# A change to a kernel

A Trainium2 kernel in Tile for eight cores. Each change is traced through the code before it is run; then its result is given, and at the end why.

## The inputs

From the reference program:

~~~python
D_MODEL = 1024
BATCH = 1
SEQ = 1024
DEPTH = 1
HEAD_DIM = 64
N_FOX_HEADS = 8
N_SB_HEADS = 8
FOX_WIDTH = N_FOX_HEADS * HEAD_DIM
SB_WIDTH = N_SB_HEADS * HEAD_DIM
MIX_WIDTH = FOX_WIDTH + SB_WIDTH
IN_COLS = 3 * FOX_WIDTH + 3 * SB_WIDTH + N_FOX_HEADS
Q_BLOCK = 128
N_MEM = 256
N_MEM_HEADS = 4
MEM_HEAD_DIM = D_MODEL // N_MEM_HEADS
D_FF = ((8 * D_MODEL // 3 + 255) // 256) * 256
CONV_WIDTH = 3
EPS = 1e-6
kernel_name = "hybrid_fox_stickbreak_memxattn_convffn"
_drawn_inputs = setup_float32
def setup_float32(seed: int = 0) -> dict:
    key = jax.random.key(0)
    ks = jax.random.split(key, 24)
    f32 = jnp.float32
    def nrm(k, shape, fan_in):
        return jax.random.normal(k, shape, f32) * (fan_in ** -0.5)
    def gain(k, shape):
        return 1.0 + 0.02 * jax.random.normal(k, shape, f32)
    return {
        "x": jax.random.normal(ks[0], (BATCH, SEQ, D_MODEL), f32),
        "mem": jax.random.normal(ks[1], (BATCH, N_MEM, D_MODEL), f32),
        "attn_norm_g": gain(ks[2], (DEPTH, D_MODEL)),
        "w_in": nrm(ks[3], (DEPTH, D_MODEL, IN_COLS), D_MODEL),
        "b_forget": jnp.linspace(1.0, 6.0, N_FOX_HEADS, dtype=f32)[None, :]
                    + 0.1 * jax.random.normal(ks[4], (DEPTH, N_FOX_HEADS), f32),
        "fox_out_g": gain(ks[5], (DEPTH, FOX_WIDTH)),
        "sb_out_g": gain(ks[6], (DEPTH, SB_WIDTH)),
        "w_out": nrm(ks[7], (DEPTH, MIX_WIDTH, D_MODEL), MIX_WIDTH),
        "xattn_norm_g": gain(ks[8], (DEPTH, D_MODEL)),
        "mem_norm_g": gain(ks[9], (DEPTH, D_MODEL)),
        "w_mq": nrm(ks[10], (DEPTH, D_MODEL, D_MODEL), D_MODEL),
        "w_mkv": nrm(ks[11], (DEPTH, D_MODEL, 2 * D_MODEL), D_MODEL),
        "w_mo": nrm(ks[12], (DEPTH, D_MODEL, D_MODEL), D_MODEL),
        "ffn_norm_g": gain(ks[13], (DEPTH, D_MODEL)),
        "w_up": nrm(ks[14], (DEPTH, D_MODEL, 2 * D_FF), D_MODEL),
        "conv_w": nrm(ks[15], (DEPTH, CONV_WIDTH, 2 * D_FF), CONV_WIDTH),
        "conv_b": 0.02 * jax.random.normal(ks[16], (DEPTH, 2 * D_FF), f32),
        "w_down": nrm(ks[17], (DEPTH, D_FF, D_MODEL), D_FF),
        "final_norm_g": gain(ks[18], (D_MODEL,)),
    }
def setup_float32(seed=0):
    import zlib
    import numpy as np
    out = dict(_drawn_inputs(seed))
    spreads = {}
    factors = {'attn_norm_g': 2.669,
     'fox_out_g': 5.226,
     'sb_out_g': 5.088,
     'xattn_norm_g': 8.0,
     'mem_norm_g': 8.0,
     'ffn_norm_g': 4.772,
     'conv_b': 4.984,
     'final_norm_g': 2.903}
    for name, (base, spread) in spreads.items():
        noise = np.random.default_rng([zlib.crc32(name.encode()), seed]).standard_normal(out[name].shape)
        drawn = base * np.exp(spread * noise) if base else spread * noise
        out[name] = __import__('jax').numpy.asarray(drawn.astype(out[name].dtype))
    for name, factor in factors.items():
        out[name] = (out[name] * factor).astype(out[name].dtype)
    return out
def setup_inputs():
    return {k: jnp.asarray(v).astype(jnp.bfloat16) for k, v in setup_float32(0).items()}
~~~

## The kernel

This version passes the check below. Parts that the changes do not touch are left out, as marked.

~~~python
import numpy as np
import concourse.bass as bass
import concourse.tile as tile
from concourse import mybir
BF = mybir.dt.bfloat16
F32 = mybir.dt.float32
F16 = mybir.dt.float16
ACT = mybir.ActivationFunctionType
ALU = mybir.AluOpType
AX = mybir.AxisListType
RG = [list(range(8))]
EPS = 1e-6
NEG = -1.0e30
D = 1024
NF = 44
EIGHT = ("core_a", "core_b", "hbm")
HEAD = ("core_a", "core_b")
def input_shard_spec():
    return {
        "b_forget": (None, EIGHT),
        "mem": (None, "hbm", None),
        "w_mq": (None, None, HEAD),
        "w_mo": (None, HEAD, None),
    }
def kernel(tc, ins, outs):
# ... lines 26 to 42 left out
    with top:
        cst = top.enter_context(tc.tile_pool(name="cst", bufs=1))
        sml = top.enter_context(tc.tile_pool(name="sml", bufs=1))
        big = top.enter_context(tc.tile_pool(name="big", bufs=1))
        K = 1024
        WUP_AT = [0, 8, 16, 24, 48, 32, 40, 61, 69]
        WDN_AT = [77, 81, 85, 89, 93, 97, 101, 105, 109, 113, 117]
        gp = nc.gpsimd
        SYNC, NOSYNC = mybir.DependencyClass.Sync, mybir.DependencyClass.NoSync
        def after(inst, others, cls=NOSYNC):
            for o in others:
                tc.add_manual_dep(inst.ins, o.ins.name, mybir.DependencyInfo(cls, mybir.DependencyReason.DATA))
            return inst
        table = {"load": None, "used": []}
        def tables(name):
            ld = nc.scalar.preload_act_table_set(name)
            after(ld, table["used"] + ([table["load"]] if table["load"] else []))
            table["load"], table["used"] = ld, []
        def act(*a, **k):
            i_ = after(nc.scalar.activation(*a, **k), [table["load"]])
            table["used"].append(i_)
            return i_
        tables("sigmoid_and_others")
        bulk = []
        def bulk_load(**k):
            i_ = nc.sync.dma_start(**k)
            if len(bulk) >= 3:
                after(i_, [bulk[-3]], SYNC)
            bulk.append(i_)
        P1 = [[1, 128]]
        def const(name, dt, shape=(128, 128), pool=cst):
            return pool.tile(list(shape), dt, name=name)
        onesh = const("onesh", F16)
        gp.memset(onesh[:], 1.0)
        jh = const("jh", F16)
        gp.affine_select(out=jh[:], in_=onesh[:], pattern=P1, compare_op=ALU.is_equal, fill=0.0,
                         base=-127, channel_multiplier=1)
        identh = const("identh", F16)
        gp.affine_select(out=identh[:], in_=onesh[:], pattern=P1, compare_op=ALU.is_equal, fill=0.0,
                         base=0, channel_multiplier=-1)
        mhalf = const("mhalf", F32, (128, 1))
        nc.vector.memset(mhalf[:], -0.5)
        xown = sml.tile([128, D], BF, name="xown")
        xoT = sml.tile([128, 8, 128], BF, name="xoT")
        presb = sml.tile([128, 128], F32, name="presb")
        wout = big.tile([128, 8, D], BF, name="wout", offset=81 * K)
        a_all = big.tile([128, 8, 8, 128], F16, name="a_all", offset=97 * K)
        b_all = big.tile([128, 8, D], F16, name="b_all", offset=113 * K)
        oT = sml.tile([128, 8, 128], F16, name="oT")
        oTr = sml.tile([128, 8, 128], F16, name="oTr")
        gT = cst.tile([128, 84], F32, name="gT")
        cwT = cst.tile([128, 132], F32, name="cwT")
        gfin = cst.tile([128, D], BF, name="gfin")
        ab = ExitStack()
        pa = ab.enter_context(tc.tile_pool(name="pa", bufs=1))
        wk = ab.enter_context(tc.tile_pool(name="wk", bufs=2))
        psA = ab.enter_context(tc.tile_pool(name="psA", bufs=1, space=bass.MemoryType.PSUM))
        sel8 = pa.tile([8, 8, 128], F32, name="sel8")
        Es = []
        for n in range(2):
            E = pa.tile([128, D + 1], F32, name=f"E{n}")
            nc.vector.memset(E[:, 0:1], 1.0)
            Es.append(E)
        def tr_ps():
            return psA.tile([128, 8, 128], F16, name="trp", tag="tr", bufs=1)
        def mm_ps():
            return psA.tile([128, 512], F32, name="mmp", tag="mm", bufs=3)
        def s_ps():
            return psA.tile([128, D], F32, name="sp", tag="s", bufs=2)
        xs = big.tile([128, 8, D], BF, name="xs", offset=16 * K)
        xT = big.tile([128, 8, D], F16, name="xT", offset=32 * K)
        wi = big.tile([128, 8, 385], BF, name="wi", offset=48 * K)
        ncb = big.tile([128, D], F32, name="ncb", offset=56 * K + 512)
        g0 = pa.tile([8, 128], BF, name="g0")
        g1 = pa.tile([76, 128], BF, name="g1")
        g2 = pa.tile([88, 128], BF, name="g2")
        g3 = pa.tile([44, 128], BF, name="g3")
        def rows(ap):
            return ap.flatten().rearrange("(a b) -> a b", b=128)
        def load_x(t):
            nc.sync.dma_start(out=xs[:, t, :], in_=x[t * 128:(t + 1) * 128, :])
        def load_wi(slot, j):
            nc.sync.dma_start(out=wi[:, :, slot * 64:slot * 64 + 64],
                              in_=w_in[:, bass.ds(pid * 64 + 512 * j, 64)].rearrange("(k p) c -> p k c", p=128))
        nc.scalar.dma_start(out=g0[:], in_=rows(ins["attn_norm_g"][:, :]))
        bfg = sml.tile([128, 1], BF, name="bfg")
        nc.scalar.dma_start(out=bfg[:], in_=ins["b_forget"][:, :].broadcast_to([128, 1]))
        for t in range(4):
            load_x(t)
        for slot, j in ((0, 0), (1, 3), (2, 1), (3, 4)):
            load_wi(slot, j)
        for t in range(4, 8):
            load_x(t)
        load_wi(4, 5)
        load_wi(5, 2)
        nc.sync.dma_start(out=wi[:, :, 384:385], in_=w_in[:, bass.ds(pid + 3072, 1)].rearrange("(k p) c -> p k c", p=128))
        ms = pa.tile([128, D], BF, name="ms")
        wq = big.tile([128, 8, 256], BF, name="wq", offset=61 * K)
        wkv = big.tile([128, 8, 2, 256], BF, name="wkv", offset=65 * K)
        wo = big.tile([128, 2, D], BF, name="wo", offset=73 * K)
# ... lines 143 to 162 left out
        def load_up(c, pool):
            t_ = pool.tile([128, 8, 2, 256], BF, name=f"wup{c}", **({"offset": WUP_AT[c] * K} if c < 9 else {}))
            for g in range(2):
                bulk_load(out=t_[:, :, g, :],
                          in_=w_up[:, g * 2816 + c * 256:g * 2816 + c * 256 + 256].rearrange("(k p) c -> p k c", p=128))
            wup[c] = t_
        for c in range(2):
            load_up(c, big)
        gps = mm_ps()
        nc.tensor.matmul(gps[:, 0:8], g0[:], identh[0:8, 0:8], start=True, stop=True)
        g_attn = cst.tile([128, 8], F32, name="g_attn")
        nc.vector.tensor_scalar_mul(g_attn[:], gps[:, 0:8], 1.0 / 32)
        gab = g_attn[:].unsqueeze(2).to_broadcast([128, 8, 128])
        junk = wk.tile([128, D], BF, name="junk", tag="junk", bufs=1)
        rx = sml.tile([128, 8], F32, name="rx")
        def rstd32(src, name, dst):
            ss = sml.tile([128, 1], F32, name=name + "_s")
            se = sml.tile([128, 1], F32, name=name + "_e")
            nc.scalar.activation(junk[:], src, ACT.Square, scale=1.0 / 1024, accum_out=ss[:])
            nc.vector.tensor_scalar_add(se[:], ss[:], EPS / 1024)
            gp.tensor_tensor(dst, se[:], mhalf[:], ALU.pow)
        def x_tile(t):
            i = 7 - t
            r = rx[:, t:t + 1]
            rstd32(xs[:, t, :], f"x{t}", r)
            jr = wk.tile([128, 128], F16, name="jr", tag="jr", bufs=3)
            nc.vector.tensor_scalar_mul(jr[:], jh[:], r)
            tp = s_ps()
            for k in range(8):
                nc.tensor.matmul(tp[:, k * 128:(k + 1) * 128], xs[:, t, k * 128:(k + 1) * 128], jr[:], start=True, stop=True)
            nc.vector.tensor_tensor(xT[:, :, i * 128:(i + 1) * 128], tp[:].rearrange("p (k q) -> p k q", k=8), gab, ALU.mult)
        qT = pa.tile([128, D], F16, name="qT")
        kT = pa.tile([128, D], F16, name="kT")
        vv = pa.tile([128, 8, 129], F16, name="vv")
        nc.vector.memset(vv[:, :, 128:129], 1.0)
        bf32 = sml.tile([128, 1], F32, name="bf32")
        nc.vector.tensor_copy(bf32[:], bfg[:])
        tt = sml.tile([128, 8], F32, name="tt")
        def qk(half_, j):
            sl = slice(half_ * 512, half_ * 512 + 512)
            ps = mm_ps()
            for k in range(8):
                nc.tensor.matmul(ps[:], wi[:, k, j * 128:(j + 1) * 128], xT[:, k, sl], start=(k == 0), stop=(k == 7))
            if j == 0:
                nc.scalar.mul(qT[:, sl], ps[:], 0.125)
            else:
                nc.vector.tensor_copy(kT[:, sl], ps[:])
        def vproj(i):
            ps = mm_ps()
            for k in range(8):
                nc.tensor.matmul(ps[:, 0:129], xT[:, k, i * 128:(i + 1) * 128], wi[:, k, 256:385], start=(k == 0), stop=(k == 7))
            nc.scalar.activation(tt[:, 7 - i:8 - i], ps[:, 128:129], ACT.Identity, bias=bf32[:])
            nc.scalar.copy(vv[:, i, 0:128], ps[:, 0:128])
        negc = sml.tile([128, 8], F32, name="negc")
        def gates():
            ab_ = sml.tile([128, 8], F32, name="ab_")
            ex = sml.tile([128, 8], F32, name="ex")
            ln = sml.tile([128, 8], F32, name="ln")
            mn = sml.tile([128, 8], F32, name="mn")
            nlf = sml.tile([128, 8], F32, name="nlf")
            nc.scalar.activation(ab_[:], tt[:], ACT.Abs)
            act(ex[:], ab_[:], ACT.Exp, scale=-1.0)
            act(ln[:], ex[:], ACT.Ln, bias=1.0)
            gp.tensor_scalar_min(mn[:], tt[:], 0.0)
            gp.tensor_tensor(nlf[:], ln[:], mn[:], ALU.subtract)
            cps = mm_ps()
            nc.tensor.matmul(cps[:, 0:8], cumt[:], nlf[:], start=True, stop=False, skip_group_check=True)
            for t in range(7):
                nc.tensor.matmul(cps[:, t + 1:8], onesf[:], nlf[:, t:t + 1].to_broadcast([128, 7 - t]), start=False,
                                 stop=(t == 6), skip_group_check=True)
            nc.scalar.copy(negc[:], cps[:, 0:8])
            rps = mm_ps()
            nc.tensor.matmul(rps[0:8, 0:128], negc[:], identf[:], start=True, stop=True)
            crow = sml.tile([8, 128], F32, name="crow")
            nc.scalar.copy(crow[:], rps[0:8, 0:128])
            for h_ in (1, 0):
                bps = mm_ps()
                for q_ in range(4):
                    nc.tensor.matmul(bps[:, q_ * 128:(q_ + 1) * 128], sel8[:, 7 - (h_ * 4 + q_), :], crow[:], start=True, stop=True)
                nc.scalar.copy(ncb[:, h_ * 512:h_ * 512 + 512], bps[:])
        osb = pa.tile([128, 8, 128], F16, name="osb")
        def scores(i, lo, mask):
            n = D - i * 128
            zp = s_ps()
            for a in range(0, n, 512):
                e = min(n, a + 512)
                nc.tensor.matmul(zp[:, a:e], qT[lo:lo + 64, i * 128:(i + 1) * 128], kT[lo:lo + 64, i * 128 + a:i * 128 + e],
                                 start=True, stop=(a > 0), skip_group_check=True)
            nc.tensor.matmul(zp[:, 0:128], identh[:], mask[:], start=False, stop=True, skip_group_check=True)
            return zp, n
        keeps = {}
        KEEP_AT = {0: 16, 1: 20, 2: 24, 3: 27.5}
        def sb_keep(i):
            zp, n = scores(i, 64, mqks)
            if i in KEEP_AT:
                keep = big.tile([128, n], F32, name=f"keep{i}", offset=int(KEEP_AT[i] * K))
            else:
                keep = pa.tile([128, n], F32, name=f"keep{i}")
            act(keep[:], zp[:, 0:n], ACT.Sigmoid, scale=-1.0)
            keeps[i] = keep
        sas = {}
        def sb_scan(i):
            n = D - i * 128
            E = Es[i % 2]
            nc.vector.tensor_tensor_scan(E[:, 1:n + 1], keeps[i][:], keeps[i][:], 1.0, ALU.mult, ALU.bypass)
            a_ = wk.tile([128, D], F16, name="a_", tag="a_")
            gp.tensor_tensor(a_[:, 0:n], E[:, 0:n], E[:, 1:n + 1], ALU.subtract)
            sas[i] = a_
        def sb_pv(i):
            nb = 8 - i
            a_ = sas[i]
            tp = tr_ps()
            for j in range(nb):
                nc.tensor.transpose(tp[:, j, :], a_[:, j * 128:(j + 1) * 128], identh[:])
            aT = wk.tile([128, 8, 128], F16, name="aT", tag="aT")
            nc.scalar.copy(aT[:, 0:nb, :], tp[:, 0:nb, :])
            op = mm_ps()
            for j in range(nb):
                nc.tensor.matmul(op[:, 0:64], aT[:, j, :], vv[:, i + j, 0:64], start=(j == 0), stop=(j == nb - 1))
            nc.scalar.copy(osb[:, i, 64:128], op[:, 0:64])
        mx = sml.tile([128, 8], F32, name="mx")
        dm = pa.tile([128, 8, 128], BF, name="dm")
        def fox_max(i):
            sp, n = scores(i, 0, mqk)
            jk = wk.tile([128, D], BF, name="jk", tag="junk", bufs=1)
            nc.vector.tensor_tensor_reduce(jk[:, 0:n], sp[:, 0:n], ncb[:, i * 128:D], 1.0, -3.0e38, ALU.add, ALU.max,
                                           mx[:, i:i + 1])
            nc.vector.tensor_scalar(dm[:, i, :], identh[:], mx[:, i:i + 1], -1.0, ALU.mult, ALU.mult)
        def fox_half(half_):
            base = half_ * 4
            pts = {}
            for j in range(7, base - 1, -1):
                nq = min(4, j - base + 1)
                sp = mm_ps()
                nc.tensor.matmul(sp[:, 0:nq * 128], kT[0:64, j * 128:(j + 1) * 128],
                                 qT[0:64, base * 128:(base + nq) * 128], start=True, stop=False, skip_group_check=True)
                nc.tensor.matmul(sp[:, 0:nq * 128], onesb[:], dm[:, base:base + nq, :], start=False,
                                 stop=(j - base >= 4), skip_group_check=True)
                if j - base < 4:
                    q_ = j - base
                    nc.tensor.matmul(sp[:, q_ * 128:(q_ + 1) * 128], identh[:], mkq[:], start=False, stop=True,
                                     skip_group_check=True)
                pt = wk.tile([128, 512], F16, name="pt", tag="pt", bufs=8)
                act(pt[:, 0:nq * 128], sp[:, 0:nq * 128], ACT.Exp, bias=negc[:, 7 - j:8 - j])
                pts[j] = pt
            for q_ in range(4):
                i = base + q_
                op = mm_ps()
                for j in range(i, 8):
                    nc.tensor.matmul(op[:, 0:65], pts[j][:, q_ * 128:(q_ + 1) * 128], vv[:, j, 64:129],
                                     start=(j == i), stop=(j == 7))
                rd = wk.tile([128, 1], F32, name="rd", tag="rd")
                nc.vector.reciprocal(rd[:], op[:, 64:65])
                nc.scalar.activation(osb[:, i, 0:64], op[:, 0:64], ACT.Copy, scale=rd[:])
        def gains():
            gps = mm_ps()
            nc.tensor.matmul(gps[:, 0:76], g1[:], identh[0:76, 0:76], start=True, stop=True)
            nc.tensor.matmul(gps[:, 128:216], g2[:], identh[0:88, 0:88], start=True, stop=True)
            nc.tensor.matmul(gps[:, 256:300], g3[:], identh[0:44, 0:44], start=True, stop=True)
            nc.scalar.copy(gT[:, 8:84], gps[:, 0:76])
            nc.scalar.copy(cwT[:, 0:88], gps[:, 128:216])
            nc.scalar.copy(cwT[:, 88:132], gps[:, 256:300])
        g_x, g_mem, g_ffn, g_o = (gT[:, 8 * i:8 * i + 8] for i in range(1, 5))
        cbT = gT[:, 40:84]
        a_s = pa.tile([128, 8, 128], F16, name="a_s")
        b_s = pa.tile([128, D], F16, name="b_s")
        mT = pa.tile([128, 8, 128], F16, name="mT")
        def memory_norm():
            gm32 = sml.tile([128, 8], F32, name="gm32")
            nc.vector.tensor_scalar_mul(gm32[:], g_mem, 1.0 / 32)
            r = sml.tile([128, 1], F32, name="rmem")
            rstd32(ms[:], "mem", r[:])
            jr = wk.tile([128, 128], F16, name="jr", tag="jr", bufs=3)
            nc.vector.tensor_scalar_mul(jr[:], identh[:], r[:])
            tp = s_ps()
            for k in range(8):
                nc.tensor.matmul(tp[:, k * 128:(k + 1) * 128], ms[:, k * 128:(k + 1) * 128], jr[:], start=True, stop=True)
            nc.vector.tensor_tensor(mT[:], tp[:].rearrange("p (k q) -> p k q", k=8),
                                    gm32[:].unsqueeze(2).to_broadcast([128, 8, 128]), ALU.mult)
        def memory_fold():
            kvT = pa.tile([128, 2, 2, 128], F16, name="kvT")
            for j in range(2):
                ps = mm_ps()
                for c in range(2):
                    for k in range(8):
                        nc.tensor.matmul(ps[:, c * 128:(c + 1) * 128], wkv[:, k, j, c * 128:(c + 1) * 128], mT[:, k, :],
                                         start=(k == 0), stop=(k == 7))
                nc.scalar.copy(kvT[:, j, :, :], ps[:, 0:256])
            wqT = big.tile([128, 2, D], BF, name="wqT", offset=77 * K)
            for c in range(2):
                tp = s_ps()
                for k in range(8):
                    nc.tensor.matmul(tp[:, k * 128:(k + 1) * 128], wq[:, k, c * 128:(c + 1) * 128], identh[:], start=True, stop=True)
                if c:
                    nc.scalar.copy(wqT[:, c, :], tp[:])
                else:
                    nc.vector.tensor_copy(wqT[:, c, :], tp[:])
            gx16 = sml.tile([128, 8], F32, name="gx16")
            nc.vector.tensor_scalar_mul(gx16[:], g_x, 1.0 / 16)
            for hf in range(2):
                ps = mm_ps()
                for k4 in range(4):
                    k = hf * 4 + k4
                    for c in range(2):
                        nc.tensor.matmul(ps[:, k4 * 128:(k4 + 1) * 128], wqT[:, c, k * 128:(k + 1) * 128], kvT[:, 0, c, :],
                                         start=(c == 0), stop=(c == 1))
                nc.vector.tensor_tensor(a_s[:, hf * 4:hf * 4 + 4, :], ps[:].rearrange("p (k m) -> p k m", k=4),
                                        gx16[:, hf * 4:hf * 4 + 4].unsqueeze(2).to_broadcast([128, 4, 128]), ALU.mult)
            for hf in range(2):
                ps = mm_ps()
                for c in range(2):
                    nc.tensor.matmul(ps[:], kvT[:, 1, c, :], wo[:, c, hf * 512:hf * 512 + 512], start=(c == 0), stop=(c == 1))
                nc.scalar.copy(b_s[:, hf * 512:hf * 512 + 512], ps[:])
        def send_ab():
            with tc.collective(replica_groups=RG, shared_outs=[a_all[:], b_all[:]], sems=2) as cc:
                i0 = cc.remote_dma_broadcast_einops(a_all[:], a_s[:], remote_sem=cc.sems[0], repeat="R p k m -> S p R k m")
                i1 = cc.remote_dma_broadcast_einops(b_all[:], b_s[:], remote_sem=cc.sems[1], repeat="R p f -> S p R f")
                cc.wait_inc(cc.sems[0], i0, acquire=[a_all[:]])
                cc.wait_inc(cc.sems[1], i1, acquire=[b_all[:]])
        presi = sml.tile([128, 1], F32, name="presi")
        def own_rows():
            ro_ = sml.tile([128, 1], F32, name="ro_")
            pres = sml.tile([128, 1], F32, name="pres")
            gp.tensor_copy(ro_[:], rx[:, bass.ds(pid, 1)])
            nc.vector.tensor_scalar(pres[:], ro_[:], 1.0 / 32, 1.0, ALU.mult, ALU.min)
            nc.vector.reciprocal(presi[:], pres[:])
            dg = wk.tile([128, 128], F32, name="dg", tag="dg", bufs=2)
            nc.vector.tensor_scalar_mul(dg[:], identf[:], pres[:])
            ps = mm_ps()
            nc.tensor.matmul(ps[:, 0:128], onesf[:], dg[:], start=True, stop=True)
            nc.vector.tensor_copy(presb[:], ps[:, 0:128])
            tp = s_ps()
            for k in range(8):
                nc.tensor.matmul(tp[:, k * 128:(k + 1) * 128], xown[:, k * 128:(k + 1) * 128], identh[:], start=True, stop=True)
            nc.scalar.copy(xoT[:], tp[:].rearrange("p (k q) -> p k q", k=8))
        for t in range(4):
            x_tile(t)
        onesb = const("onesb", BF)
        nc.vector.memset(onesb[:], 1.0)
        onesf = const("onesf", F32)
        nc.vector.memset(onesf[:], 1.0)
        epsx = const("epsx", F32, (128, 1))
        nc.vector.memset(epsx[:], EPS / 1024)
        epsc = const("epsc", F32, (128, 1))
        nc.vector.memset(epsc[:], EPS)
# ... lines 408 to 413 left out
        mkq = const("mkq", BF)
        cumt = const("cumt", F32)
        gp.affine_select(out=mqks[:], in_=zb[:], pattern=P1, compare_op=ALU.is_gt,
                         fill=NEG, base=0, channel_multiplier=-1)
        gp.affine_select(out=cumt[:], in_=onesf[:], pattern=[[-1, 128]], compare_op=ALU.is_ge,
                         fill=0.0, base=0, channel_multiplier=1)
        gp.affine_select(out=mqk[:], in_=zb[:], pattern=P1, compare_op=ALU.is_ge,
                         fill=NEG, base=0, channel_multiplier=-1)
        gp.affine_select(out=mkq[:], in_=zb[:], pattern=[[-1, 128]], compare_op=ALU.is_ge,
                         fill=NEG, base=0, channel_multiplier=1)
        identf = const("identf", F32)
# ... lines 425 to 427 left out
        gp.memset(half[0:64, 0:64], 1.0 / 512)
        gp.memset(half[64:128, 64:128], 1.0 / 512)
        hm8 = const("hm8", F32, (128, 8))
        hm = const("hm", F32, (128, 1))
        gp.memset(hm8[:], 1.0)
        gp.memset(hm8[:, 0:1], 0.0)
        gp.tensor_copy(hm[:], hm8[:, bass.ds(pid, 1)])
        gp.affine_select(out=sel8[:], in_=onesf[0:8, :].unsqueeze(1).to_broadcast([8, 8, 128]), pattern=[[1, 8], [0, 128]],
                         compare_op=ALU.is_equal, fill=0.0, base=0, channel_multiplier=-1)
        qk(1, 0)
        x_tile(4)
        x_tile(5)
        qk(1, 1)
        x_tile(6)
        x_tile(7)
        for i in (7, 6, 5, 4):
            sb_keep(i)
        qk(0, 0)
        qk(0, 1)
        for i in range(7, -1, -1):
            vproj(i)
        for i in (7, 6, 5, 4):
            sb_scan(i)
        for i in (3, 2, 1, 0):
            sb_keep(i)
        tables("natural_log_exp_and_others")
        gates()
        gains()
        memory_norm()
        sb_scan(3)
        sb_pv(7)
        sb_pv(6)
        memory_fold()
        send_ab()
        for i in (7, 6, 5, 4):
            fox_max(i)
        sb_scan(2)
        sb_pv(5)
        fox_half(1)
        sb_pv(4)
        fox_max(3)
        sb_pv(3)
        fox_max(2)
        sb_scan(1)
        fox_max(1)
        sb_pv(2)
        fox_max(0)
        sb_scan(0)
        sb_pv(1)
        fox_half(0)
        sb_pv(0)
        own_rows()
        for hf in (1, 0):
            tp = tr_ps()
            for i in range(4 * hf, 4 * hf + 4):
                nc.tensor.transpose(tp[:, 7 - i, :], osb[:, i, :], jh[:])
            s_ = slice(4 * (1 - hf), 4 * (1 - hf) + 4)
            nc.vector.tensor_copy(oT[:, s_, :], tp[:, s_, :])
        with tc.collective(replica_groups=RG, shared_outs=[oTr[:]], sems=1) as cc:
            i0 = cc.remote_dma_broadcast_einops(oTr[:], oT[:], remote_sem=cc.sems[0], rearrange="R p S f -> S p R f")
            cc.wait_inc(cc.sems[0], i0, acquire=[oTr[:]])
        ab.close()
        wk = top.enter_context(tc.tile_pool(name="wk2", bufs=2))
        pc = top.enter_context(tc.tile_pool(name="pc", bufs=1, reuse_waits="tile"))
        for c in range(2, 9):
            load_up(c, big)
        for c in range(9, 11):
            load_up(c, pc)
        x1T = pc.tile([128, 8, 128], F32, name="x1T")
        x2T = pc.tile([128, 8, 128], F32, name="x2T")
        h3T = pc.tile([128, 8, 130], F16, name="h3T")
        mixT = pc.tile([128, 8, 128], F16, name="mixT")
        h2T = pc.tile([128, 8, 128], F16, name="h2T")
        hsnd = pc.tile([128, 16], F16, name="hsnd")
        hrcv = pc.tile([128, 8, 16], F16, name="hrcv")
        cx = ExitStack()
        psC = cx.enter_context(tc.tile_pool(name="psC", bufs=1, space=bass.MemoryType.PSUM))
        def half_ps():
            return psC.tile([128, 4, 128], F32, name="hp", tag="h", bufs=4)
        def stat_ps():
            return psC.tile([128, 128], F32, name="st", tag="st", bufs=2)
        def rstd_act(ps, n, name):
            l_ = wk.tile([128, n], F32, name=name + "_l")
            r_ = wk.tile([128, n], F32, name=name + "_r")
            act(l_[:], ps, ACT.Ln, bias=epsc[:])
            act(r_[:], l_[:], ACT.Exp, scale=-0.5)
            return r_
        H4 = (slice(0, 4), slice(4, 8))
        sq = wk.tile([128, 8, 128], BF, name="sq", tag="sq", bufs=2)
# ... lines 517 to 521 left out
        oTg = wk.tile([128, 8, 128], F32, name="oTg", tag="f4", bufs=2)
# ... lines 523 to 526 left out
        sq1 = wk.tile([128, 8, 128], BF, name="sq1", tag="sq", bufs=2)
# ... lines 528 to 540 left out
        scl = sml.tile([128, 1], F32, name="scl")
        nscl = sml.tile([128, 1], F32, name="nscl")
        nc.vector.tensor_tensor(scl[:], r1[:], presi[:], ALU.mult)
        nc.vector.tensor_scalar_mul(nscl[:], scl[:], -1.0)
        lps = [psC.tile([128, 512], F32, name="lp", tag="h", bufs=4) for _ in range(2)]
# ... lines 546 to 549 left out
        pn = wk.tile([128, 8, 128], F16, name="pn", tag="pn", bufs=1)
        mx4 = sml.tile([128, 4], F32, name="mx4")
        nm4 = sml.tile([128, 4], F32, name="nm4")
        den = sml.tile([128, 4], F32, name="den")
        rden = sml.tile([128, 4], F32, name="rden")
        pe = wk.tile([128, 4, 256], F16, name="pe", tag="pe", bufs=1)
        pT = wk.tile([128, 8, 128], F16, name="pT", tag="pT", bufs=1)
        tp = psC.tile([128, 8, 128], F16, name="tp2", tag="t", bufs=1)
        for hf in range(2):
# ... lines 559 to 572 left out
        sq2 = wk.tile([128, 8, 128], BF, name="sq2", tag="sq", bufs=2)
# ... lines 574 to 584 left out
        x2g = wk.tile([128, 8, 128], F32, name="x2g", tag="f4", bufs=2)
# ... lines 586 to 598 left out
        for c in range(11):
            t_ = big.tile([128, 2, D], BF, name=f"wdn{c}", offset=WDN_AT[c] * K)
# ... lines 601 to 604 left out
        psF = fx.enter_context(tc.tile_pool(name="psF", bufs=1, space=bass.MemoryType.PSUM))
        d0 = psF.tile([128, 512], F32, name="d0", tag="d0")
        d1 = psF.tile([128, 512], F32, name="d1", tag="d1")
# ... lines 608 to 611 left out
        def up_main(j, lo):
            u = psF.tile([128, 130], F32, name="u", tag="u", bufs=6)
            g, jj = divmod(j, 22)
            w = wup[jj // 2]
            for k in range(8):
                nc.tensor.matmul(u[:, lo:130], w[:, k, g, jj % 2 * 128:jj % 2 * 128 + 128], h3T[:, k, lo:130],
                                 start=(k == 0), stop=(k == 7))
            return u
        def up_halo(j, u):
            g, jj = divmod(j, 22)
            w = wup[jj // 2]
            for k in range(8):
                nc.tensor.matmul(u[:, 0:2], w[:, k, g, jj % 2 * 128:jj % 2 * 128 + 128], h3T[:, k, 0:2],
                                 start=(k == 0), stop=(k == 7))
        def conv(j, u):
            y0 = wk.tile([128, 128], F32, name="y0", tag="y0", bufs=3)
            nc.scalar.activation(y0[:], u[:, 2:130], ACT.Identity, bias=cbT[:, j:j + 1], scale=cwT[:, 88 + j:89 + j])
            y1 = wk.tile([128, 128], F32, name="y1", tag="y1", bufs=3)
            nc.vector.scalar_tensor_tensor(y1[:], u[:, 1:129], cwT[:, 44 + j:45 + j], y0[:], ALU.mult, ALU.add)
            y2 = wk.tile([128, 128], BF, name="y2", tag="y2", bufs=4)
            nc.vector.scalar_tensor_tensor(y2[:], u[:, 0:128], cwT[:, j:j + 1], y1[:], ALU.mult, ALU.add)
            return y2
        def down(j, act):
            for hf, dd in enumerate((d0, d1)):
                nc.tensor.matmul(dd[:], act[:], wdn[j // 2][:, j % 2, hf * 512:hf * 512 + 512], start=False, stop=(j == 21),
                                 skip_group_check=True)
        pend = []
        us = {}
        EARLY = 3
# ... lines 641 to 643 left out
        for j in range(22):
# ... lines 645 to 651 left out
            sg = wk.tile([128, 128], BF, name="sg", tag="sg")
            act(sg[:], ys[0][:], ACT.Silu)
            gv = wk.tile([128, 128], BF, name="gv", tag="gv", bufs=4)
# ... lines 655 to 660 left out
        y = pc.tile([128, D], BF, name="y")
        junk2 = wk.tile([128, 512], BF, name="junk2", tag="junk2", bufs=1)
        ss3 = sml.tile([128, 2], F32, name="ss3")
        for hf, dd in enumerate((d0, d1)):
            nc.scalar.activation(junk2[:], dd[:], ACT.Square, scale=1.0 / 32, accum_out=ss3[:, hf:hf + 1])
        v3 = sml.tile([128, 1], F32, name="v3")
        nc.vector.scalar_tensor_tensor(v3[:], ss3[:, 0:1], EPS, ss3[:, 1:2], ALU.add, ALU.add)
        r3 = sml.tile([128, 1], F32, name="r3")
        nc.gpsimd.tensor_tensor(r3[:], v3[:], mhalf[:], ALU.pow)
        for hf, dd in enumerate((d0, d1)):
            s_ = slice(hf * 512, hf * 512 + 512)
            nc.vector.scalar_tensor_tensor(y[:, s_], dd[:], r3[:], gfin[:, s_], ALU.mult, ALU.mult)
        yall = big.tile([128, 8, D], BF, name="yall", offset=0)
# ... lines 674 to 680 left out
~~~

## The check

Each version is built for the chip and then run in the instruction-level simulator with its race detector on. The run must end, and the outputs must be finite and agree with the reference within bounds. A version can fail by a data race, a semaphore race, a deadlock, NaN or inf, wrong values, a read of memory that it has not written, or a refusal by the build. The simulator fills memory that was never written with NaN and refuses most reads of bytes that still belong to an earlier tile. Tile gives a tile its slot at its first write; tiles of one tag take their slots in the order in which the code first writes them, while other ready work may be reordered; a deadlock over slots is found when the kernel is built.

## Change 1, to the kernel above

~~~diff
--- before.py
+++ after.py
@@ -112,7 +112,7 @@
         xs = big.tile([128, 8, D], BF, name="xs", offset=16 * K)
         xT = big.tile([128, 8, D], F16, name="xT", offset=32 * K)
         wi = big.tile([128, 8, 385], BF, name="wi", offset=48 * K)
-        ncb = big.tile([128, D], F32, name="ncb", offset=56 * K + 512)
+        wis = big.tile([128, 8, 385], F16, name="wis", offset=54 * K + 64)
         g0 = pa.tile([8, 128], BF, name="g0")
         g1 = pa.tile([76, 128], BF, name="g1")
         g2 = pa.tile([88, 128], BF, name="g2")
@@ -127,11 +127,11 @@
         nc.scalar.dma_start(out=g0[:], in_=rows(ins["attn_norm_g"][:, :]))
         bfg = sml.tile([128, 1], BF, name="bfg")
         nc.scalar.dma_start(out=bfg[:], in_=ins["b_forget"][:, :].broadcast_to([128, 1]))
-        for t in range(4):
+        for t in range(6):
             load_x(t)
         for slot, j in ((0, 0), (1, 3), (2, 1), (3, 4)):
             load_wi(slot, j)
-        for t in range(4, 8):
+        for t in range(6, 8):
             load_x(t)
         load_wi(4, 5)
         load_wi(5, 2)
@@ -168,29 +168,47 @@
             wup[c] = t_
         for c in range(2):
             load_up(c, big)
-        gps = mm_ps()
-        nc.tensor.matmul(gps[:, 0:8], g0[:], identh[0:8, 0:8], start=True, stop=True)
+        man = ExitStack()
+        man.enter_context(tc.manual_schedule(engines={mybir.EngineType.PE, mybir.EngineType.Activation,
+                                                      mybir.EngineType.DVE, mybir.EngineType.Pool}))
+        def warm(n):
+            du = mm_ps()
+            for _ in range(n):
+                nc.tensor.matmul(du[:], onesh[:], onesw[:], start=True, stop=True)
         g_attn = cst.tile([128, 8], F32, name="g_attn")
-        nc.vector.tensor_scalar_mul(g_attn[:], gps[:, 0:8], 1.0 / 32)
-        gab = g_attn[:].unsqueeze(2).to_broadcast([128, 8, 128])
+        ncb = big.tile([128, D], F32, name="ncb", offset=48 * K)
         junk = wk.tile([128, D], BF, name="junk", tag="junk", bufs=1)
         rx = sml.tile([128, 8], F32, name="rx")
         def rstd32(src, name, dst):
             ss = sml.tile([128, 1], F32, name=name + "_s")
             se = sml.tile([128, 1], F32, name=name + "_e")
             nc.scalar.activation(junk[:], src, ACT.Square, scale=1.0 / 1024, accum_out=ss[:])
-            nc.vector.tensor_scalar_add(se[:], ss[:], EPS / 1024)
+            gp.tensor_scalar_add(se[:], ss[:], EPS / 1024)
             gp.tensor_tensor(dst, se[:], mhalf[:], ALU.pow)
-        def x_tile(t):
-            i = 7 - t
-            r = rx[:, t:t + 1]
-            rstd32(xs[:, t, :], f"x{t}", r)
+        xps = {}
+        def xa(t):
+            rstd32(xs[:, t, :], f"x{t}", rx[:, t:t + 1])
+        def xb(t):
             jr = wk.tile([128, 128], F16, name="jr", tag="jr", bufs=3)
-            nc.vector.tensor_scalar_mul(jr[:], jh[:], r)
+            nc.vector.tensor_scalar_mul(jr[:], jh[:], rx[:, t:t + 1])
             tp = s_ps()
             for k in range(8):
                 nc.tensor.matmul(tp[:, k * 128:(k + 1) * 128], xs[:, t, k * 128:(k + 1) * 128], jr[:], start=True, stop=True)
-            nc.vector.tensor_tensor(xT[:, :, i * 128:(i + 1) * 128], tp[:].rearrange("p (k q) -> p k q", k=8), gab, ALU.mult)
+            xps[t] = tp
+        def xc(t, eng):
+            i = 7 - t
+            src = xps[t][:].rearrange("p (k q) -> p k q", k=8)
+            dst = xT[:, :, i * 128:(i + 1) * 128]
+            if eng == "a":
+                nc.scalar.copy(dst, src)
+            else:
+                nc.vector.tensor_copy(dst, src)
+        def gain_in():
+            gps = mm_ps()
+            nc.tensor.matmul(gps[:, 0:8], g0[:], identh[0:8, 0:8], start=True, stop=True)
+            nc.vector.tensor_scalar_mul(g_attn[:], gps[:, 0:8], 1.0 / 32)
+        def gain_w(lo, hi):
+            gp.tensor_tensor(wis[:, :, lo:hi], wi[:, :, lo:hi], g_attn[:].unsqueeze(2).to_broadcast([128, 8, hi - lo]), ALU.mult)
         qT = pa.tile([128, D], F16, name="qT")
         kT = pa.tile([128, D], F16, name="kT")
         vv = pa.tile([128, 8, 129], F16, name="vv")
@@ -202,7 +220,7 @@
             sl = slice(half_ * 512, half_ * 512 + 512)
             ps = mm_ps()
             for k in range(8):
-                nc.tensor.matmul(ps[:], wi[:, k, j * 128:(j + 1) * 128], xT[:, k, sl], start=(k == 0), stop=(k == 7))
+                nc.tensor.matmul(ps[:], wis[:, k, j * 128:(j + 1) * 128], xT[:, k, sl], start=(k == 0), stop=(k == 7))
             if j == 0:
                 nc.scalar.mul(qT[:, sl], ps[:], 0.125)
             else:
@@ -210,36 +228,38 @@
         def vproj(i):
             ps = mm_ps()
             for k in range(8):
-                nc.tensor.matmul(ps[:, 0:129], xT[:, k, i * 128:(i + 1) * 128], wi[:, k, 256:385], start=(k == 0), stop=(k == 7))
+                nc.tensor.matmul(ps[:, 0:129], xT[:, k, i * 128:(i + 1) * 128], wis[:, k, 256:385], start=(k == 0), stop=(k == 7))
             nc.scalar.activation(tt[:, 7 - i:8 - i], ps[:, 128:129], ACT.Identity, bias=bf32[:])
             nc.scalar.copy(vv[:, i, 0:128], ps[:, 0:128])
         negc = sml.tile([128, 8], F32, name="negc")
-        def gates():
+        nlf = sml.tile([128, 8], F32, name="nlf")
+        def gates1():
             ab_ = sml.tile([128, 8], F32, name="ab_")
             ex = sml.tile([128, 8], F32, name="ex")
             ln = sml.tile([128, 8], F32, name="ln")
             mn = sml.tile([128, 8], F32, name="mn")
-            nlf = sml.tile([128, 8], F32, name="nlf")
             nc.scalar.activation(ab_[:], tt[:], ACT.Abs)
             act(ex[:], ab_[:], ACT.Exp, scale=-1.0)
             act(ln[:], ex[:], ACT.Ln, bias=1.0)
-            gp.tensor_scalar_min(mn[:], tt[:], 0.0)
-            gp.tensor_tensor(nlf[:], ln[:], mn[:], ALU.subtract)
+            nc.vector.tensor_scalar_min(mn[:], tt[:], 0.0)
+            nc.vector.tensor_tensor(nlf[:], ln[:], mn[:], ALU.subtract)
+        def gates2():
             cps = mm_ps()
             nc.tensor.matmul(cps[:, 0:8], cumt[:], nlf[:], start=True, stop=False, skip_group_check=True)
             for t in range(7):
                 nc.tensor.matmul(cps[:, t + 1:8], onesf[:], nlf[:, t:t + 1].to_broadcast([128, 7 - t]), start=False,
                                  stop=(t == 6), skip_group_check=True)
             nc.scalar.copy(negc[:], cps[:, 0:8])
+        crow = sml.tile([8, 128], F32, name="crow")
+        def gates3():
             rps = mm_ps()
             nc.tensor.matmul(rps[0:8, 0:128], negc[:], identf[:], start=True, stop=True)
-            crow = sml.tile([8, 128], F32, name="crow")
             nc.scalar.copy(crow[:], rps[0:8, 0:128])
-            for h_ in (1, 0):
-                bps = mm_ps()
-                for q_ in range(4):
-                    nc.tensor.matmul(bps[:, q_ * 128:(q_ + 1) * 128], sel8[:, 7 - (h_ * 4 + q_), :], crow[:], start=True, stop=True)
-                nc.scalar.copy(ncb[:, h_ * 512:h_ * 512 + 512], bps[:])
+        def gates4(h_):
+            bps = mm_ps()
+            for q_ in range(4):
+                nc.tensor.matmul(bps[:, q_ * 128:(q_ + 1) * 128], sel8[:, 7 - (h_ * 4 + q_), :], crow[:], start=True, stop=True)
+            nc.scalar.copy(ncb[:, h_ * 512:h_ * 512 + 512], bps[:])
         osb = pa.tile([128, 8, 128], F16, name="osb")
         def scores(i, lo, mask):
             n = D - i * 128
@@ -266,7 +286,9 @@
             E = Es[i % 2]
             nc.vector.tensor_tensor_scan(E[:, 1:n + 1], keeps[i][:], keeps[i][:], 1.0, ALU.mult, ALU.bypass)
             a_ = wk.tile([128, D], F16, name="a_", tag="a_")
-            gp.tensor_tensor(a_[:, 0:n], E[:, 0:n], E[:, 1:n + 1], ALU.subtract)
+            for a in range(0, n, 512):
+                e = min(n, a + 512)
+                gp.tensor_tensor(a_[:, a:e], E[:, a:e], E[:, a + 1:e + 1], ALU.subtract)
             sas[i] = a_
         def sb_pv(i):
             nb = 8 - i
@@ -288,32 +310,31 @@
             nc.vector.tensor_tensor_reduce(jk[:, 0:n], sp[:, 0:n], ncb[:, i * 128:D], 1.0, -3.0e38, ALU.add, ALU.max,
                                            mx[:, i:i + 1])
             nc.vector.tensor_scalar(dm[:, i, :], identh[:], mx[:, i:i + 1], -1.0, ALU.mult, ALU.mult)
-        def fox_half(half_):
+        pts = {}
+        def fox_p(half_, j):
             base = half_ * 4
-            pts = {}
-            for j in range(7, base - 1, -1):
-                nq = min(4, j - base + 1)
-                sp = mm_ps()
-                nc.tensor.matmul(sp[:, 0:nq * 128], kT[0:64, j * 128:(j + 1) * 128],
-                                 qT[0:64, base * 128:(base + nq) * 128], start=True, stop=False, skip_group_check=True)
-                nc.tensor.matmul(sp[:, 0:nq * 128], onesb[:], dm[:, base:base + nq, :], start=False,
-                                 stop=(j - base >= 4), skip_group_check=True)
-                if j - base < 4:
-                    q_ = j - base
-                    nc.tensor.matmul(sp[:, q_ * 128:(q_ + 1) * 128], identh[:], mkq[:], start=False, stop=True,
-                                     skip_group_check=True)
-                pt = wk.tile([128, 512], F16, name="pt", tag="pt", bufs=8)
-                act(pt[:, 0:nq * 128], sp[:, 0:nq * 128], ACT.Exp, bias=negc[:, 7 - j:8 - j])
-                pts[j] = pt
-            for q_ in range(4):
-                i = base + q_
-                op = mm_ps()
-                for j in range(i, 8):
-                    nc.tensor.matmul(op[:, 0:65], pts[j][:, q_ * 128:(q_ + 1) * 128], vv[:, j, 64:129],
-                                     start=(j == i), stop=(j == 7))
-                rd = wk.tile([128, 1], F32, name="rd", tag="rd")
-                nc.vector.reciprocal(rd[:], op[:, 64:65])
-                nc.scalar.activation(osb[:, i, 0:64], op[:, 0:64], ACT.Copy, scale=rd[:])
+            nq = min(4, j - base + 1)
+            sp = mm_ps()
+            nc.tensor.matmul(sp[:, 0:nq * 128], kT[0:64, j * 128:(j + 1) * 128],
+                             qT[0:64, base * 128:(base + nq) * 128], start=True, stop=False, skip_group_check=True)
+            nc.tensor.matmul(sp[:, 0:nq * 128], onesb[:], dm[:, base:base + nq, :], start=False,
+                             stop=(j - base >= 4), skip_group_check=True)
+            if j - base < 4:
+                q_ = j - base
+                nc.tensor.matmul(sp[:, q_ * 128:(q_ + 1) * 128], identh[:], mkq[:], start=False, stop=True,
+                                 skip_group_check=True)
+            pt = wk.tile([128, 512], F16, name="pt", tag="pt", bufs=8)
+            act(pt[:, 0:nq * 128], sp[:, 0:nq * 128], ACT.Exp, bias=negc[:, 7 - j:8 - j])
+            pts[half_, j] = pt
+        def fox_o(half_, q_):
+            i = half_ * 4 + q_
+            op = mm_ps()
+            for j in range(i, 8):
+                nc.tensor.matmul(op[:, 0:65], pts[half_, j][:, q_ * 128:(q_ + 1) * 128], vv[:, j, 64:129],
+                                 start=(j == i), stop=(j == 7))
+            rd = wk.tile([128, 1], F32, name="rd", tag="rd")
+            nc.vector.reciprocal(rd[:], op[:, 64:65])
+            nc.scalar.activation(osb[:, i, 0:64], op[:, 0:64], ACT.Copy, scale=rd[:])
         def gains():
             gps = mm_ps()
             nc.tensor.matmul(gps[:, 0:76], g1[:], identh[0:76, 0:76], start=True, stop=True)
@@ -339,17 +360,19 @@
                 nc.tensor.matmul(tp[:, k * 128:(k + 1) * 128], ms[:, k * 128:(k + 1) * 128], jr[:], start=True, stop=True)
             nc.vector.tensor_tensor(mT[:], tp[:].rearrange("p (k q) -> p k q", k=8),
                                     gm32[:].unsqueeze(2).to_broadcast([128, 8, 128]), ALU.mult)
-        def memory_fold():
-            kvT = pa.tile([128, 2, 2, 128], F16, name="kvT")
-            for j in range(2):
+        kvT = pa.tile([128, 2, 2, 128], F16, name="kvT")
+        wqT = big.tile([128, 2, D], BF, name="wqT", offset=77 * K)
+        gx16 = sml.tile([128, 8], F32, name="gx16")
+        def fold_kv(j):
+            if True:
                 ps = mm_ps()
                 for c in range(2):
                     for k in range(8):
                         nc.tensor.matmul(ps[:, c * 128:(c + 1) * 128], wkv[:, k, j, c * 128:(c + 1) * 128], mT[:, k, :],
                                          start=(k == 0), stop=(k == 7))
                 nc.scalar.copy(kvT[:, j, :, :], ps[:, 0:256])
-            wqT = big.tile([128, 2, D], BF, name="wqT", offset=77 * K)
-            for c in range(2):
+        def fold_wq(c):
+            if True:
                 tp = s_ps()
                 for k in range(8):
                     nc.tensor.matmul(tp[:, k * 128:(k + 1) * 128], wq[:, k, c * 128:(c + 1) * 128], identh[:], start=True, stop=True)
@@ -357,9 +380,10 @@
                     nc.scalar.copy(wqT[:, c, :], tp[:])
                 else:
                     nc.vector.tensor_copy(wqT[:, c, :], tp[:])
-            gx16 = sml.tile([128, 8], F32, name="gx16")
-            nc.vector.tensor_scalar_mul(gx16[:], g_x, 1.0 / 16)
-            for hf in range(2):
+        def fold_a(hf):
+            if hf == 0:
+                nc.vector.tensor_scalar_mul(gx16[:], g_x, 1.0 / 16)
+            if True:
                 ps = mm_ps()
                 for k4 in range(4):
                     k = hf * 4 + k4
@@ -368,7 +392,8 @@
                                          start=(c == 0), stop=(c == 1))
                 nc.vector.tensor_tensor(a_s[:, hf * 4:hf * 4 + 4, :], ps[:].rearrange("p (k m) -> p k m", k=4),
                                         gx16[:, hf * 4:hf * 4 + 4].unsqueeze(2).to_broadcast([128, 4, 128]), ALU.mult)
-            for hf in range(2):
+        def fold_b(hf):
+            if True:
                 ps = mm_ps()
                 for c in range(2):
                     nc.tensor.matmul(ps[:], kvT[:, 1, c, :], wo[:, c, hf * 512:hf * 512 + 512], start=(c == 0), stop=(c == 1))
@@ -395,8 +420,33 @@
             for k in range(8):
                 nc.tensor.matmul(tp[:, k * 128:(k + 1) * 128], xown[:, k * 128:(k + 1) * 128], identh[:], start=True, stop=True)
             nc.scalar.copy(xoT[:], tp[:].rearrange("p (k q) -> p k q", k=8))
-        for t in range(4):
-            x_tile(t)
+        onesw = const("onesw", F16, (128, 512), pool=pa)
+        nc.vector.memset(onesw[:], 1.0)
+        xa(0)
+        warm(14)
+        gain_in()
+        xa(1)
+        xb(0)
+        xa(2)
+        xb(1)
+        xc(0, "d")
+        xa(3)
+        xb(2)
+        xc(1, "d")
+        warm(2)
+        xa(4)
+        xb(3)
+        xc(2, "d")
+        gain_w(0, 128)
+        warm(2)
+        xa(5)
+        xb(4)
+        xc(3, "d")
+        gain_w(128, 256)
+        xb(5)
+        xc(4, "d")
+        xa(6)
+        xa(7)
         onesb = const("onesb", BF)
         nc.vector.memset(onesb[:], 1.0)
         onesf = const("onesf", F32)
@@ -435,48 +485,85 @@
         gp.affine_select(out=sel8[:], in_=onesf[0:8, :].unsqueeze(1).to_broadcast([8, 8, 128]), pattern=[[1, 8], [0, 128]],
                          compare_op=ALU.is_equal, fill=0.0, base=0, channel_multiplier=-1)
         qk(1, 0)
-        x_tile(4)
-        x_tile(5)
+        xb(6)
+        xc(5, "d")
+        xb(7)
+        xc(6, "a")
         qk(1, 1)
-        x_tile(6)
-        x_tile(7)
+        xc(7, "a")
+        gain_w(256, 385)
+        sb_keep(7)
+        sb_keep(6)
+        qk(0, 0)
+        sb_scan(7)
+        sb_scan(6)
+        sb_keep(5)
+        sb_keep(4)
+        qk(0, 1)
+        sb_scan(5)
+        sb_scan(4)
         for i in (7, 6, 5, 4):
-            sb_keep(i)
-        qk(0, 0)
-        qk(0, 1)
-        for i in range(7, -1, -1):
             vproj(i)
-        for i in (7, 6, 5, 4):
-            sb_scan(i)
-        for i in (3, 2, 1, 0):
-            sb_keep(i)
+        sb_keep(0)
+        sb_scan(0)
+        sb_pv(7)
+        sb_keep(1)
+        sb_pv(6)
+        vproj(3)
+        vproj(2)
+        sb_scan(1)
+        sb_keep(2)
+        vproj(1)
+        vproj(0)
+        sb_keep(3)
         tables("natural_log_exp_and_others")
-        gates()
+        gates1()
         gains()
+        sb_pv(5)
+        gates2()
         memory_norm()
+        sb_pv(4)
+        gates3()
+        sb_scan(2)
+        fold_kv(0)
+        gates4(0)
+        gates4(1)
+        fold_kv(1)
+        sb_pv(0)
+        fox_max(0)
+        fox_max(1)
+        fold_wq(0)
+        fold_wq(1)
+        fox_max(2)
+        fox_max(3)
         sb_scan(3)
-        sb_pv(7)
-        sb_pv(6)
-        memory_fold()
+        sb_pv(1)
+        fold_a(0)
+        fold_a(1)
+        fold_b(0)
+        fold_b(1)
+        fox_p(0, 7)
+        fox_p(0, 6)
         send_ab()
-        for i in (7, 6, 5, 4):
-            fox_max(i)
-        sb_scan(2)
-        sb_pv(5)
-        fox_half(1)
-        sb_pv(4)
-        fox_max(3)
+        fox_max(4)
+        fox_p(0, 5)
+        fox_p(0, 4)
+        fox_max(5)
+        sb_pv(2)
+        fox_p(0, 3)
+        fox_p(0, 2)
+        fox_max(6)
+        fox_p(0, 1)
+        fox_p(0, 0)
+        fox_max(7)
         sb_pv(3)
-        fox_max(2)
-        sb_scan(1)
-        fox_max(1)
-        sb_pv(2)
-        fox_max(0)
-        sb_scan(0)
-        sb_pv(1)
-        fox_half(0)
-        sb_pv(0)
+        for q_ in (3, 2, 1, 0):
+            fox_o(0, q_)
+        for j in (7, 6, 5, 4):
+            fox_p(1, j)
         own_rows()
+        for q_ in (3, 2, 1, 0):
+            fox_o(1, q_)
         for hf in (1, 0):
             tp = tr_ps()
             for i in range(4 * hf, 4 * hf + 4):
@@ -486,6 +573,7 @@
         with tc.collective(replica_groups=RG, shared_outs=[oTr[:]], sems=1) as cc:
             i0 = cc.remote_dma_broadcast_einops(oTr[:], oT[:], remote_sem=cc.sems[0], rearrange="R p S f -> S p R f")
             cc.wait_inc(cc.sems[0], i0, acquire=[oTr[:]])
+        man.close()
         ab.close()
         wk = top.enter_context(tc.tile_pool(name="wk2", bufs=2))
         pc = top.enter_context(tc.tile_pool(name="pc", bufs=1, reuse_waits="tile"))
~~~

### Trace

1. The hunks, in order.
 - `ncb` moves from 56.5 K to 48 K. A new `wis` (F16, 8x385) sits at 54 K + 64.
 - Six x tiles load before the weights.
 - `tc.manual_schedule` opens for PE, Activation, DVE and Pool, and closes before `ab.close()`.
 - `rstd32` moves its add to Pool. `x_tile` splits into `xa`, `xb`, `xc`. The gain moves into `wis` through `gain_w`.
 - `qk` and `vproj` read `wis`. `gates` splits in four, with `nlf` computed on DVE. `sb_scan` subtracts in 512-column pieces.
 - `fox_half` becomes `fox_p` and `fox_o`. `memory_fold` splits into `fold_*`.
 - `onesw` is added in `pa`, and the whole call sequence is reordered. Tags touched include `a_` (2), `pt` (8), `jr` (3), `s` (2), `mm` (3), `tr` (1).

2. Placement. `wi` is 8·385·2 = 6160 bytes, 49152 to 55312. `wis` starts at 54·1024 + 64 = 55360 and ends at 61520, below `wq` at 62464. `ncb` takes 49152 to 53248, over `wi`. The last reads of `wi` are `gain_w(256, 385)`. The first write of `ncb` is in `gates4(0)`, much later, so that slot wait can be met. `keep0` to `keep3` begin at 16, 20, 24 and 27.5 K and end at 20, 23.5, 27 and 30 K, over `xs`. The last `xs` read is `xb(7)`, before `sb_keep(0)`. Nothing here blocks.

3. Who writes the new names? `onesw` gets `nc.vector.memset(onesw[:], 1.0)` before `warm(14)`. `g_attn` is written in `gain_in()`, before `gain_w(0, 128)`. `wis` columns 0:128 and 128:256 are written before `qk(1, 0)` and `qk(1, 1)`, and 256:385 before the first `vproj`. `gain_w` is a Pool operation on SBUF only, so GpSimd's bar from PSUM does not touch it. The gain index is (p, k), the same contraction index as xT's, so moving it to the weight side keeps the product.

4. The `s` tag, two slots. PE order is `xb(0)`, `xb(1)`, then `xb(2)` after `xc(0)` and `xb(3)` after `xc(1)`. `xb(4)` follows `xc(2)`, and `xb(5)` follows `xc(3)`. `xb(6)` needs `xc(4)`, written before it, and `xb(7)` needs `xc(5)`, also before it. Each release precedes its taker, so the tag does not jam. `qk(1, *)` reads xT columns 512:1024, blocks 4 to 7, from t = 3 to 0, all copied by then; `qk(0, *)` follows `xc(7)`.

5. The `pt` tag, eight slots. `fox_p(0, 7)` to `fox_p(0, 0)` take eight. `fox_p(1, 7)` needs one of the eight released, and the four `fox_o(0, q_)` stand before it. The order suits the slots.

6. The `a_` tag. `a_ = wk.tile([128, D], F16, name="a_", tag="a_")` has no own `bufs`, so `wk`'s `bufs=2` holds. The first writer is Pool's `gp.tensor_tensor(a_[:, a:e], ...)`; the last readers are PE's transposes in `sb_pv`.
 Scan order: 7, 6, 5, 4, 0, 1, 2, 3. Release order by `sb_pv`: 7, 6, 5, 4, 0, 1, 2, 3. Slots:
 - `a_`(7) slot 0, `a_`(6) slot 1.
 - `a_`(5) needs `sb_pv(7)`, `a_`(4) needs `sb_pv(6)`.
 - `a_`(0) needs `sb_pv(5)`, `a_`(1) needs `sb_pv(4)`.
 - `a_`(2) needs `sb_pv(0)`, `a_`(3) needs `sb_pv(1)`.
 The two orders match. The question is whether any engine, held to written order, has something between a wait and its release.

7. First trips. Pool stops at the subtract of scan 5 until `sb_pv(7)` transposes. PE before that has `qk(0, 1)`, `vproj` 7 to 4 and `scores(0, ...)`; these need `wis`, xT, qT, kT and PSUM slots released by ACT or by DVE work already able to run. None need a Pool instruction behind that subtract. `sb_pv(7)` runs and `a_`(5) is written; `sb_keep(1)` and `sb_pv(6)` follow, and `a_`(4) is written. DVE's scan 0 needs `Es[0]` free of scan 4's subtract, and scan 1 needs `Es[1]` free of scan 5's; both come free.

8. Middle trip. Pool next has the subtract of scan 0, waiting for `sb_pv(5)`. PE before `sb_pv(5)` has `vproj` 3 to 0, keeps 2 and 3, and `gains()`, none of which need Pool past this point. `sb_pv(5)` runs and `a_`(0) is written.
 Pool then reaches the subtract of scan 1, two pieces for n = 896. It waits for the slot of `a_`(4), released by `sb_pv(4)`'s transposes.

9. What stands on PE before `sb_pv(4)`? The written order is
 `sb_pv(5)`, `gates2()`, `memory_norm()`, `sb_pv(4)`.
 `gates2` needs `nlf`, now on DVE after scan 1, which needs `keep1` from ACT and the freed `Es[1]`; it passes. `memory_norm` needs `jr`, from `nc.vector.tensor_scalar_mul(jr[:], identh[:], r[:])`, and `r` comes from `rstd32(ms[:], "mem", r[:])`, whose last two instructions are `gp.tensor_scalar_add(se[:], ss[:], EPS / 1024)` and `gp.tensor_tensor(dst, se[:], mhalf[:], ALU.pow)`. Both are on Pool, and both are traced after `sb_scan(1)`, which stands before `sb_keep(2)`.

10. The cycle, link by link.
 - Pool: subtract of scan 1 waits for the release of `a_`(4), that is, for `sb_pv(4)` on PE.
 - PE: `sb_pv(4)` stands behind `memory_norm`'s eight matmuls with `jr` as operand.
 - DVE: `jr` waits for `r`.
 - Pool: the pow that writes `r` stands behind the subtract of scan 1.
 Could an engine step round it? The Trainium skill's PSUM page says the ScalarE, VectorE and GpSimdE queues are strict FIFO, and that MATMULs start and complete in program order. A free scheduler could move the memory pow ahead of the subtract, but `tc.manual_schedule(engines={...})` names PE and Pool, so the written order is what they get.

11. Could the slot be free otherwise? With two slots, after `a_`(5) is released, `a_`(0) holds that one until `sb_pv(0)`, later still. `a_`(4) holds the other, and no transpose of it comes before `sb_pv(4)`. The Pool count is forced: subtracts of 7, 6, 5, 4, 0 completed, the sixth blocked. Moving the add in `rstd32` to Pool is not the cause by itself, as the pow was there already.

12. Remaining places. `nlf` and `crow` are hoisted and written before `gates2` and `gates4` read them. `fold_a(0)` writes `gx16` before `fold_a(1)` uses it. `fox_max(i)` reads `ncb` after both `gates4` calls. `sb_pv(0)` reads vv blocks 0 to 7 after all `vproj`. `own_rows` and the final transposes follow their writers. These add no earlier fault.

13. Weighing. Values, placement and first writers hold up. The `a_` slots against the fixed Pool and PE orders give a closed wait: scan 1's subtract, `sb_pv(4)`, `memory_norm`'s matmuls, the memory pow. It does not depend on timing. The one reservation is that `manual_schedule` is taken to keep traced order on the engines it names. The forecast is a deadlock over slots, found at build.

Verdict before the run: it deadlocks (chance of passing: 5 in 100).

### Result

The version deadlocked.

~~~text
concourse.bass_interp.DeadlockException: Deadlock detected!
Tile a__597 (needed by I-598, InstTensorTensor from kernel.py::291) is waiting for a slot of tag 'a_' (without tag= or offset=, a tile's tag is its name) of pool 'wk' (bufs=2); all of that tag's slots are held by a__496, a__549.
Tile wup3_1129 (needed by I-1130, InstDMACopy from kernel.py::68) is waiting for a slot of tag 'offset=24576 bytes=8192 bufs=1 align_bytes=32' of pool 'big' (bufs=1); live tiles on the bytes of that tag's free slots: keep2_604, keep3_632.
If the tiles on a line above must be live at the same time, raise bufs= for their tag or give some of them another tag.
If tiles on the same bytes must be live at the same time, give one of them other bytes, for example with offset= or a larger ring window.
Core 0, ins I-599, InstTensorTensor from kernel.py::291 deadlocked waiting for instruction I-598, InstTensorTensor from kernel.py::291 to start in instruction I-599
Core 0, ins I-678, InstTensorScalarPtr from kernel.py::186 deadlocked waiting for instruction I-599, InstTensorTensor from kernel.py::291 to start in instruction I-678
Core 0, ins I-679, InstTensorTensor from kernel.py::187 deadlocked waiting for instruction I-678, InstTensorScalarPtr from kernel.py::186 to complete in instruction I-679
Core 0, ins I-681, InstTensorScalarPtr from kernel.py::357 deadlocked waiting for instruction I-679, InstTensorTensor from kernel.py::187 to complete in instruction I-681
Core 0, ins I-683, InstMatmult from kernel.py::360 deadlocked waiting for instruction I-681, InstTensorScalarPtr from kernel.py::357 to complete in instruction I-683
Core 0, ins I-684, InstMatmult from kernel.py::360 deadlocked waiting for instruction I-681, InstTensorScalarPtr from kernel.py::357 to complete in instruction I-684
Core 0, ins I-684, InstMatmult from kernel.py::360 deadlocked waiting for instruction I-683, InstMatmult from kernel.py::360 to start in instruction I-684
[cut]
~~~

## Trying a fix

Steps 9 and 10 found this fault: a__597 is scan 1's tile, a__496 and a__549 those of scans 4 and 0, I-678 and I-679 the memory add and pow, I-683 the held matmul. The repair must release a__496 first: `sb_pv(4)` before `memory_norm()`.

~~~diff
--- before.py
+++ after.py
@@ -522,6 +522,6 @@
         sb_pv(5)
         gates2()
+        sb_pv(4)
         memory_norm()
-        sb_pv(4)
         gates3()
         sb_scan(2)
~~~

Before `sb_pv(4)` PE now has only `gates2()`, fed by ACT and DVE, so its transposes free the slot, scan 1's subtract runs and the memory add and pow follow. Scans 2 and 3 then wait for `sb_pv(0)` and `sb_pv(1)`, neither of which needs Pool work behind them. The `wup3` wait ends with scans 2 and 3. The `tr` and `aT` slots keep their order. A race or wrong value further on, hidden so far, is the remaining risk. Chance of passing: 88 in 100.

The patched version passed the check.

The passing run confirms the cause and the swap; the patched version was not run on a chip. It cures the fault and gives up only the place of `memory_norm()` ahead of `sb_pv(4)`. "PE now has only `gates2()`" holds only after `sb_pv(5)`, and `gates2()` also reads Pool's early `cumt`. "Must release a__496 first" is too strong: the memory `rstd32` ahead of `sb_scan(1)`, or a third `a_` slot, would also break the cycle.

## Why change 1 failed

The deciding rule is that `tc.manual_schedule` holds the engines it names to written order. It comes from the message's "to start" link between two Pool instructions that share no data. The earlier kernel had the two `a_` slots and the Pool `pow` too, but no manual schedule, so ready work could pass a blocked subtract. The `wup3` line is a consequence: `keep2` and `keep3` are read by scans 2 and 3, behind the block.

On a chip. The build stops while the instructions are being ordered, so no program exists and nothing reaches a chip.

The trace in hindsight. The forecast was right, and by the real cause. Steps 9 and 10 decided it, and step 11's count of holders agrees with the message. The printed links show all of the chain but the transposes of `sb_pv(4)`, which the code supplies.

Step 10 rested on a reading of `tc.manual_schedule`, whose definition is not printed; step 13 said so, and the message settles it. The trace did not list the `wup3` wait, which follows from the same block. It named no second fault, and the patched version, which differs only in the order of two calls, showed none.

To carry over. When a change fixes the written order of several engines, walk each rotating tag: for every first write that needs a slot, list what stands before the releasing read on its engine, and check that neither it nor the releasing read needs, directly or through other engines, an instruction queued behind that write.
